# A change to a kernel

A Trainium2 kernel in Tile for eight cores. Each change is traced through the code before it is run; then its result is given, and at the end why.

## The inputs

From the reference program:

~~~python
D_MODEL = 1024
BATCH = 1
SEQ = 1024
DEPTH = 1
DEC_BATCH = 1
DEC_SEQ = 512
PAST_LEN = 128
MIX_WIDTH = D_MODEL
MLA_HEADS = 8
QK_NOPE = 64
QK_ROPE = 32
V_HEAD = 64
MLA_WIDTH = MLA_HEADS * V_HEAD
Q_LORA = 256
KV_LORA = 256
FNET_GROUPS = 4
FNET_WIDTH = MIX_WIDTH - MLA_WIDTH
FNET_GROUP_DIM = FNET_WIDTH // FNET_GROUPS
IN_COLS = Q_LORA + KV_LORA + QK_ROPE + FNET_WIDTH
D_FF = 2816
CONV_W = 3
ROPE_THETA = 10000.0
RMS_EPS = 1e-6
Q_BLOCK = 128
ATTN_SCALE = 1.0 / math.sqrt(QK_NOPE + QK_ROPE)
kernel_name = "hybrid_mla_fnet_convffn_encoder"
_drawn_inputs = setup_float32
def setup_float32(seed: int = 0) -> dict:
    key = jax.random.key(0)
    ks = jax.random.split(key, 20)
    f32 = jnp.float32
    def nrm(k, shape, fan_in):
        return jax.random.normal(k, shape, f32) * (fan_in ** -0.5)
    def gain(k, dim):
        return 1.0 + 0.02 * jax.random.normal(k, (DEPTH, dim), f32)
    return {
        "x_prompt": jax.random.normal(ks[0], (BATCH, SEQ, D_MODEL), f32),
        "x_sample": jax.random.normal(ks[1], (DEC_BATCH, DEC_SEQ, D_MODEL), f32),
        "g_pre_mix": gain(ks[2], D_MODEL),
        "w_in": nrm(ks[3], (DEPTH, D_MODEL, IN_COLS), D_MODEL),
        "g_q": gain(ks[4], Q_LORA),
        "w_uq": nrm(ks[5], (DEPTH, Q_LORA, MLA_HEADS * (QK_NOPE + QK_ROPE)), Q_LORA),
        "g_kv": gain(ks[6], KV_LORA),
        "w_ukv": nrm(ks[7], (DEPTH, KV_LORA, MLA_HEADS * (QK_NOPE + V_HEAD)), KV_LORA),
        "w_fnet": nrm(ks[8], (DEPTH, FNET_GROUPS, FNET_GROUP_DIM, FNET_GROUP_DIM), FNET_GROUP_DIM),
        "w_out": nrm(ks[9], (DEPTH, MIX_WIDTH, D_MODEL), MIX_WIDTH),
        "g_post_mix": gain(ks[10], D_MODEL),
        "g_pre_ffn": gain(ks[11], D_MODEL),
        "w_gate": nrm(ks[12], (DEPTH, D_MODEL, D_FF), D_MODEL),
        "w_up": nrm(ks[13], (DEPTH, D_MODEL, D_FF), D_MODEL),
        "conv_w": nrm(ks[14], (DEPTH, CONV_W, D_FF), CONV_W),
        "conv_b": 0.01 * jax.random.normal(ks[15], (DEPTH, D_FF), f32),
        "w_down": nrm(ks[16], (DEPTH, D_FF, D_MODEL), D_FF),
        "g_post_ffn": gain(ks[17], D_MODEL),
    }
def setup_float32(seed=0):
    import zlib
    import numpy as np
    out = dict(_drawn_inputs(seed))
    spreads = {}
    factors = {'g_pre_mix': 3.33,
     'g_q': 8.0,
     'g_kv': 8.0,
     'g_post_mix': 3.536,
     'g_pre_ffn': 3.388,
     'conv_b': 22.834,
     'g_post_ffn': 17.762}
    for name, (base, spread) in spreads.items():
        noise = np.random.default_rng([zlib.crc32(name.encode()), seed]).standard_normal(out[name].shape)
        drawn = base * np.exp(spread * noise) if base else spread * noise
        out[name] = __import__('jax').numpy.asarray(drawn.astype(out[name].dtype))
    for name, factor in factors.items():
        out[name] = (out[name] * factor).astype(out[name].dtype)
    return out
def setup_inputs():
    return {k: jnp.asarray(v).astype(jnp.bfloat16) for k, v in setup_float32(0).items()}
~~~

## The kernel

This version passes the check below.

~~~python
import math
import ml_dtypes
import numpy as np
import concourse.bass as bass
from concourse import mybir
from concourse.libnrt import PhysicalAddress, get_dma_mask_from_physical, logical_to_physical_core_id
BF = mybir.dt.bfloat16
FH = mybir.dt.float16
F32 = mybir.dt.float32
ALU = mybir.AluOpType
AF = mybir.ActivationFunctionType
AX = mybir.AxisListType
ALL = ("core_a", "core_b", "hbm")
GROUPS = [list(range(8))]
EPS = 1e-6
NF = 22
MSCALE = 256.0
def input_shard_spec():
    return {
        "x_prompt": (None, ALL, None),
        "x_sample": (None, ALL, None),
        "w_uq": (None, None, ALL),
        "w_ukv": (None, None, ALL),
    }
def _tables():
    l = np.arange(128)
    a = 2 * np.pi * (np.outer(l, l) % 128) / 128
    sc = 1 / math.sqrt(128)
    ident = np.eye(128)
    cst = np.concatenate([ident, np.cos(a) * sc, -np.sin(a) * sc], 1).astype(np.float16)
    tp = np.zeros((8, 128, 8, 256), np.float16)
    ts = np.zeros((8, 128, 8, 128), np.float16)
    for r in range(8):
        k = np.arange(r * 128, r * 128 + 128)
        s = np.arange(1024).reshape(8, 128)
        a = 2 * np.pi * ((s[:, :, None] * k) % 1024) / 1024
        tp[r, :, :, :128] = (np.cos(a) / 32).transpose(1, 0, 2)
        tp[r, :, :, 128:] = (np.sin(a) / 32).transpose(1, 0, 2)
        k = np.arange(r * 64, r * 64 + 64)
        s = np.arange(512).reshape(8, 64)
        a = 2 * np.pi * ((s[:, :, None] * k) % 512) / 512
        for h in range(2):
            ts[r, h * 64 : h * 64 + 64, :, :64] = (np.cos(a) / math.sqrt(512)).transpose(1, 0, 2)
            ts[r, h * 64 : h * 64 + 64, :, 64:] = (np.sin(a) / math.sqrt(512)).transpose(1, 0, 2)
    tp = tp.reshape(8 * 128, 2048)
    ts = ts.reshape(8 * 128, 1024)
    pos = np.arange(1024, dtype=np.float32)
    inv = 10000.0 ** (-np.arange(0, 32, 2, dtype=np.float32) / 32)
    ang = (pos[:, None] * inv[None, :]).astype(np.float32).T
    c, s = np.cos(ang), np.sin(ang)
    rope = np.concatenate([c, c, -s, s], 0).astype(np.float16)
    rope_all = rope
    rope = np.concatenate([np.concatenate([rope[:, r * 128 : r * 128 + 128], rope[:, r * 64 : r * 64 + 64]], 1) for r in range(8)], 0)
    j = np.arange(128)
    pair = (j[:, None] % 64 == j[None, :] % 64).astype(np.float32)
    return cst, tp, ts, rope, pair, rope_all
def kernel(tc, ins, outs):
    nc = tc.nc
    cst, tp, ts, rope, pair, rope_all = _tables()
    d_cst = nc.inline_tensor(cst, "t_cst")
    d_tp = nc.inline_tensor(tp, "t_tp")
    d_ts = nc.inline_tensor(ts, "t_ts")
    d_rope = nc.inline_tensor(rope, "t_rope")
    d_rall = nc.inline_tensor(rope_all, "t_rall")
    d_pair = nc.inline_tensor(pair, "t_pair")
    pid = nc.partition_id()
    V, S, G, T, Y = nc.vector, nc.scalar, nc.gpsimd, nc.tensor, nc.sync
    x_p, x_s = ins["x_prompt"][0], ins["x_sample"][0]
    w_in, w_out = ins["w_in"][0], ins["w_out"][0]
    SYNC = mybir.DependencyInfo(mybir.DependencyClass.Sync, mybir.DependencyReason.DATA)
    def after(a, b):
        tc.add_manual_dep(a.ins, b.ins.name, SYNC, reason="gate")
    PEE, ACE, DVE, PLE = mybir.EngineType.PE, mybir.EngineType.Activation, mybir.EngineType.DVE, mybir.EngineType.Pool
    with (
        tc.sbuf_pool(name="keep", bufs=1) as keep,
        tc.psum_pool(name="ps", bufs=1) as pp,
    ):
        def b1(name):
            return pp.tile([128, 512], F32, name=name, tag="b1", bufs=3)
        def b2(name):
            return pp.tile([128, 1024], F32, name=name, tag="b2", bufs=2)
        def bo(name):
            return pp.tile([128, 512], F32, name=name, tag="po", bufs=1)
        xr = keep.tile([128, 3, 512], BF, name="xr")
        gT = keep.tile([128, 108], F32, name="gT")
        gpm2 = keep.tile([128, 512], BF, name="gpm2")
        gpf2 = keep.tile([128, 512], BF, name="gpf2")
        cs = keep.tile([128, 384], FH, name="cs")
        pr = keep.tile([128, 128], F32, name="pr")
        eps = keep.tile([128, 1], F32, name="eps")
        ident = cs[:, 0:128]
        T9 = keep.tile([128, 9, 192], FH, name="T9")
        fT = keep.tile([128, 4, 192], FH, name="fT")
        x1 = keep.tile([128, 3, 512], F32, name="x1")
        h2 = keep.tile([128, 8, 196], FH, name="h2")
        hsend = keep.tile([128, 32], FH, name="hsend")
        hall = keep.tile([128, 10, 32], FH, name="hall")
        act = keep.tile([128, NF, 194], BF, name="act")
        wo = keep.tile([128, 8, 1024], BF, name="wo")
        wup = keep.tile([128, 8, 2816], BF, name="wup")
        scr = keep.tile([128, 1024], BF, name="scr")
        st = keep.tile([128, 32], F32, name="st")
        wz = keep.tile([128, 512], BF, name="wz")
        def rstd(dst, ssq, n, p=128):
            S.activation(dst, ssq, AF.Ln, scale=1.0 / n, bias=eps[0:p, :])
            S.activation(dst, dst, AF.Exp, scale=-0.5)
        def warm(n):
            d = bo("warm")
            for _ in range(n):
                T.matmul(d[:], wz[:, 0:128], wz[:], start=True, stop=True)
        with tc.sbuf_pool(name="early", bufs=1) as ea:
            xp = ea.tile([128, 1024], BF, name="xp")
            xs = ea.tile([64, 1024], BF, name="xs")
            win = ea.tile([128, 8, 1056], BF, name="win")
            gr = ea.tile([108, 128], BF, name="gr")
            wkr = ea.tile([128, 8, 64], BF, name="wkr")
            hT = ea.tile([128, 8, 192], FH, name="hT")
            lat = ea.tile([128, 4, 192], FH, name="lat")
            lqa = ea.tile([128, 8, 384], FH, name="lqa")
            lkv = ea.tile([128, 8, 384], FH, name="lkv")
            krs = ea.tile([128, 192], FH, name="krs")
            kall = ea.tile([128, 8, 192], FH, name="kall")
            qall = ea.tile([128, 8, 128], FH, name="qall")
            rpg = ea.tile([128, 1024], FH, name="rpg")
            ub = ea.tile([128, 768], FH, name="ub")
            uall = ea.tile([128, 8, 768], FH, name="uall")
            tpt = ea.tile([128, 8, 256], FH, name="tpt")
            tst = ea.tile([128, 8, 128], FH, name="tst")
            rpo = ea.tile([128, 192], FH, name="rpo")
            wq = ea.tile([128, 2, 128], BF, name="wq")
            wkv = ea.tile([128, 2, 128], BF, name="wkv")
            wf = ea.tile([128, 4, 128], BF, name="wf")
            M12 = ea.tile([128, 2, 512], FH, name="M12")
            qs = ea.tile([128, 512], FH, name="qs")
            ks = ea.tile([128, 512], FH, name="ks")
            va = ea.tile([128, 12, 65], FH, name="va")
            ones = ea.tile([128, 128], BF, name="ones")
            asrc = ea.tile([64, 8, 192], FH, name="asrc")
            GH = [ea.tile([128, 512], FH, name=f"GH{i}") for i in range(3)]
            sq = scr[:, 0:768].rearrange("p (a t) -> p a t", a=4)
            rsb = ea.tile([128, 2, 192], F32, name="rsb")
            xnp = ea.tile([128, 1024], FH, name="xnp")
            xns = ea.tile([64, 1024], FH, name="xns")
            idb = ea.tile([128, 128], BF, name="idb")
            gatet = ea.tile([128, 8], FH, name="gatet")
            rtk = ea.tile([128, 2, 192], FH, name="rtk")
            mx = ea.tile([128, 12], F32, name="mx")
            mh = ea.tile([128, 12], FH, name="mh")
            rc = ea.tile([128, 12], F32, name="rc")
            w3 = w_in.rearrange("(k p) n -> p k n", p=128)
            Y.dma_start(out=xp[:], in_=x_p)
            Y.dma_start(out=xs[:], in_=x_s)
            off = 0
            offs = {}
            Y.dma_start(out=cs[:], in_=d_cst[:, :])
            for n, cnt in (("g_pre_mix", 8), ("g_q", 2), ("g_kv", 2), ("g_pre_ffn", 8), ("conv_b", 22)):
                (Y if n == "g_pre_mix" else G).dma_start(out=gr[off : off + cnt, :], in_=ins[n][0].rearrange("(r c) -> r c", c=128))
                offs[n] = off
                off += cnt
            G.dma_start(out=gr[off : off + 66, :], in_=ins["conv_w"][0].rearrange("j (r c) -> (j r) c", c=128))
            offs["conv_w"] = off
            Y.dma_start(out=win[:, :, 256:544], in_=w3[:, :, 256:544])
            Y.dma_start(out=win[:, :, 0:256], in_=w3[:, :, 0:256])
            Y.dma_start(out=wkv[:], in_=ins["w_ukv"][0].rearrange("(c p) n -> p c n", p=128))
            Y.dma_start(out=wq[:, :, 0:96], in_=ins["w_uq"][0].rearrange("(c p) n -> p c n", p=128))
            Y.dma_start(out=rpo[64:128, :], in_=d_rope[bass.ds(pid * 64, 64), :])
            Y.dma_start(out=win[:, :, 544:1056], in_=w3[:, :, 544:1056])
            Y.dma_start(out=rpg[64:128, :], in_=d_rall[:, :])
            Y.dma_start(out=wf[:], in_=ins["w_fnet"][0].rearrange("g l d -> l g d"))
            with tc.manual_schedule(engines={PEE, ACE, DVE}):
                S.preload_act_table_set("natural_log_exp_and_others")
                V.memset(wz[:], 0.0)
                V.memset(eps[:], EPS)
                V.memset(ones[:], 1.0 / 256)
                G.memset(kall[96:128, :, :], MSCALE)
                G.memset(ks[96:128, :], MSCALE)
                G.memset(va[:, :, 64:65], 1.0)
                G.memset(act[:, :, 128:130], 0.0)
                G.memset(hall[:], 0.0)
                warm(10)
                S.activation(scr[:], xp[:], AF.Square, accum_out=st[:, 0:1])
                rstd(st[:, 0:1], st[:, 0:1], 1024)
                V.scalar_tensor_tensor(xns[:], xs[:], 1.0, xs[:], ALU.mult, ALU.mult, accum_out=st[0:64, 1:2])
                rstd(st[0:64, 1:2], st[0:64, 1:2], 1024, 64)
                V.tensor_copy(idb[:], ident)
                gps = b1("gps")
                gpsb = gps[:].bitcast(BF)
                V.tensor_scalar(xnp[:], xp[:], st[:, 0:1], None, ALU.mult)
                V.tensor_scalar(xns[:], xs[:], st[0:64, 1:2], None, ALU.mult)
                T.transpose(gpsb[:, 0:8], gr[0:8, :], idb[0:8, 0:8])
                V.tensor_copy(gT[:, 0:8], gpsb[:, 0:8])
                for xn, P, c0 in ((xnp, 128, 0), (xns, 64, 128)):
                    tps = b1("tps")
                    tv = tps[:].bitcast(FH).rearrange("p (k t) -> p k t", k=8)[:, :, 0:P]
                    for k in range(8):
                        T.transpose(tv[:, k, :], xn[:, k * 128 : (k + 1) * 128], cs[0:P, 0:P])
                    if P == 128:
                        V.tensor_tensor(hT[:, :, 0:128], tv, gT[:, 0:8].unsqueeze(2).to_broadcast([128, 8, 128]), ALU.mult)
                    else:
                        for k in range(4):
                            S.activation(hT[:, k, 128:192], tv[:, k, :], AF.Copy, scale=gT[:, k : k + 1])
                        V.tensor_tensor(hT[:, 4:8, 128:192], tv[:, 4:8, :], gT[:, 4:8].unsqueeze(2).to_broadcast([128, 4, 64]), ALU.mult)
                warm(4)
                G.tensor_copy(wkr[:, :, 0:32], win[:, :, 512:544])
                G.tensor_copy(wkr[:, :, 32:48], win[:, :, 528:544])
                G.tensor_copy(wkr[:, :, 48:64], win[:, :, 512:528])
                G.tensor_copy(wq[:, :, 96:112], wq[:, :, 80:96])
                G.tensor_copy(wq[:, :, 112:128], wq[:, :, 64:80])
                lps = {}
                def lat_mm(w, i):
                    if i == 0:
                        lps[w] = b1("pl")
                    for k in range(8):
                        T.matmul(lps[w][:, i * 192 : i * 192 + 192], win[:, k, (2 * w + i) * 128 : (2 * w + i) * 128 + 128],
                                 hT[:, k, :], start=k == 0, stop=k == 7)
                    if i == 1:
                        S.activation(sq[:, 2 * w : 2 * w + 2, :], lps[w][:, 0:384].rearrange("p (i t) -> p i t", i=2), AF.Square)
                def lat_norm(w):
                    ms = bo("ms")
                    for i in range(2):
                        T.matmul(ms[:, 0:192], ones[:], sq[:, 2 * w + i, :], start=i == 0, stop=i == 1)
                    rstd(rsb[:, w, :], ms[:, 0:192], 1)
                    for i in range(2):
                        V.scalar_tensor_tensor(lat[:, 2 * w + i, :], lps[w][:, i * 192 : i * 192 + 192],
                                               gT[:, 8 + 2 * w + i : 9 + 2 * w + i], rsb[:, w, :], ALU.mult, ALU.mult)
                gps1 = b1("gps1")
                gps1b = gps1[:].bitcast(BF)
                T.transpose(gps1b[:, 0:12], gr[0:12, :], idb[0:12, 0:12])
                V.tensor_copy(gT[:, 8:12], gps1b[:, 8:12])
            pTs, atk = {}, {}
            lkvv = lkv[:].rearrange("p r (c t) -> p r c t", c=2)
            lqav = lqa[:].rearrange("p r (c t) -> p r c t", c=2)
            def krope():
                pk = b1("pkr")
                for k in range(8):
                    T.matmul(pk[64:128, 0:192], wkr[:, k, :], hT[:, k, :], start=k == 0, stop=k == 7)
                V.tensor_tensor(rtk[64:128, 0, :], pk[64:128, 0:192], rpo[64:128, :], ALU.mult)
                V.tensor_tensor(krs[64:96, :], rtk[64:96, 0, :], rtk[96:128, 0, :], ALU.add)
            pus_ = {}
            def u_mm(k0, k1):
                if k0 == 0:
                    pus_["p"] = b2("pu")
                for k in range(k0, k1):
                    T.matmul(pus_["p"][:, 0:512], hT[:, k, 0:128], win[:, k, 544:1056], start=k == 0, stop=k == 7)
                if k1 == 8:
                    S.activation(ub[:, 0:512], pus_["p"][:, 0:512], AF.Copy)
            def us_mm():
                pus = b2("pus")
                for k in range(8):
                    for h in range(2):
                        T.matmul(pus[h * 64 : h * 64 + 64, 0:256], hT[:, k, 128:192],
                                 win[:, k, 544 + h * 256 : 800 + h * 256], start=k == 0, stop=k == 7)
                S.activation(ub[:, 512:768], pus[:, 0:256], AF.Copy)
            def gains():
                gps2 = b1("gps2")
                gps2b = gps2[:].bitcast(BF)
                T.transpose(gps2b[:, 0:108], gr[:], idb[0:108, 0:108])
                V.tensor_copy(gT[:, 12:108], gps2b[:, 12:108])
            def k_mm():
                pk = [b1("pkk"), b1("pkk")]
                for c in range(2):
                    for h in range(2):
                        T.matmul(pk[h][h * 64 : h * 64 + 64, :].rearrange("p (r t) -> p r t", r=4), wkv[:, c, 0:64],
                                 lkvv[:, h * 4 : h * 4 + 4, c, 0:128], start=c == 0, stop=c == 1)
                S.activation(kall[0:64, 0:4, 0:128], pk[0][0:64, :].rearrange("p (r t) -> p r t", r=4), AF.Copy)
                V.tensor_copy(kall[0:64, 4:8, 0:128], pk[1][64:128, :].rearrange("p (r t) -> p r t", r=4))
            def ks_mm():
                pk = b1("pks")
                for c in range(2):
                    T.matmul(pk[0:64, :].rearrange("p (r t) -> p r t", r=8), wkv[:, c, 0:64], lkvv[:, :, c, 128:192], start=c == 0, stop=c == 1)
                S.activation(ks[0:64, :], pk[0:64, :], AF.Copy)
            def v_mm():
                pvv = b2("pv")
                for r in range(8):
                    for c in range(2):
                        T.matmul(pvv[:, r * 64 : r * 64 + 64], lkvv[:, r, c, 0:128], wkv[:, c, 64:128], start=c == 0, stop=c == 1)
                S.activation(va[:, 0:8, 0:64], pvv[:, 0:512].rearrange("p (r d) -> p r d", r=8), AF.Copy)
            def vs_mm():
                pvv = b2("pvs")
                for r in range(8):
                    h = r % 2
                    for c in range(2):
                        T.matmul(pvv[h * 64 : h * 64 + 64, r // 2 * 64 : r // 2 * 64 + 64], lkvv[:, r, c, 128:192], wkv[:, c, 64:128],
                                 start=c == 0, stop=c == 1)
                S.activation(va[:, 8:12, 0:64], pvv[:, 0:256].rearrange("p (r d) -> p r d", r=4), AF.Copy)
            def q_mm(i):
                pn, pq = b1("pqn"), (bo if i == 1 else b1)("pqr")
                t = 8 if i == 2 else 4
                dst = qs if i == 2 else qall[:, 4 * i : 4 * i + 4, :].rearrange("p r t -> p (r t)")
                pos = slice(512 * (i % 2), 512 * (i % 2) + 512)
                for c in range(2):
                    rhs = lqav[:, :, c, 128:192] if i == 2 else lqav[:, 4 * i : 4 * i + 4, c, 0:128]
                    T.matmul(pq[64:128, :].rearrange("p (r t) -> p r t", r=t), wq[:, c, 64:128], rhs, start=c == 0, stop=c == 1)
                    T.matmul(pn[0:64, :].rearrange("p (r t) -> p r t", r=t), wq[:, c, 0:64], rhs, start=c == 0, stop=c == 1)
                rtq = ea.tile([128, 512], FH, name="rtq", bufs=2)
                V.tensor_tensor(rtq[64:128, :], pq[64:128, :], rpg[64:128, pos], ALU.mult)
                S.activation(dst[0:64, :], pn[0:64, :], AF.Copy)
                V.tensor_tensor(dst[64:96, :], rtq[64:96, :], rtq[96:128, :], ALU.add)
            def pass1(j):
                s1 = b2("s1")
                for h in range(2):
                    T.matmul(s1[:, h * 512 : h * 512 + 512].rearrange("p (r t) -> p r t", r=4), qall[0:96, j, :],
                             kall[0:96, h * 4 : h * 4 + 4, 0:128], start=True, stop=True)
                V.reduce_max(mx[:, j : j + 1], s1[:], AX.X)
            def pass1s(i):
                s1 = b2("s1s")
                for h in range(2):
                    T.matmul(s1[:, h * 512 : h * 512 + 512], qs[0:96, (2 * i + h) * 128 : (2 * i + h) * 128 + 128], ks[0:96, :], start=True, stop=True)
                V.reduce_max(mx[:, 8 + 2 * i : 10 + 2 * i], s1[:].rearrange("p (h k) -> p h k", h=2), AX.X)
            def m12():
                for i in range(2):
                    pm = b1("pm12")
                    T.matmul(pm[:], cs[:, 128 + i * 128 : 256 + i * 128], wf[:].rearrange("l g d -> l (g d)"), start=True, stop=True)
                    S.activation(M12[:, i, :], pm[:], AF.Copy)
            qn = lambda ch: 2 if ch < 4 else 4
            def mhs(ch):
                j = ch * 2
                V.tensor_scalar(mh[:, j : j + qn(ch)], mx[:, j : j + qn(ch)], -1.0 / MSCALE, None, ALU.mult)
            def maxrow(ch):
                pr96 = bo("pr96")
                for qt in range(qn(ch)):
                    T.matmul(pr96[96:97, qt * 128 : qt * 128 + 128], mh[:, ch * 2 + qt : ch * 2 + qt + 1], ident, start=True, stop=True, tile_position=(0, 96))
                if ch < 4:
                    S.activation(qall[96:97, 2 * ch : 2 * ch + 2, :], pr96[96:97, 0:256].rearrange("p (r t) -> p r t", r=2), AF.Copy)
                else:
                    S.activation(qs[96:97, :], pr96[96:97, :], AF.Copy)
            s2s = {}
            def pass2s_mm(i):
                s2s[i] = b2("s2s")
                for j in range(2):
                    kt = 2 * i + j
                    T.matmul(s2s[i][:, j * 512 : j * 512 + 512], ks[0:97, kt * 128 : kt * 128 + 128], qs[0:97, :], start=True, stop=True)
            def pass2s_exp(i):
                if i == 0:
                    pTs[4] = ea.tile([128, 4, 512], FH, name="pT", tag="pT", bufs=3)
                S.activation(pTs[4][:, 2 * i : 2 * i + 2, :].rearrange("p k q -> p (k q)"), s2s[i][:], AF.Exp, scale=1.0 / math.sqrt(96.0))
            def pass2(ch, i):
                if i == 0:
                    pTs[ch] = ea.tile([128, 8, 256], FH, name="pT", tag="pT", bufs=3)
                s2 = b1("s2")
                for j in range(2):
                    T.matmul(s2[:, j * 256 : j * 256 + 256].rearrange("p (r t) -> p r t", r=2), kall[0:97, 2 * i + j, 0:128],
                             qall[0:97, 2 * ch : 2 * ch + 2, :], start=True, stop=True)
                S.activation(pTs[ch][:, 2 * i : 2 * i + 2, :].rearrange("p k q -> p (k q)"), s2[:], AF.Exp, scale=1.0 / math.sqrt(96.0))
            def pv(ch):
                kn = 8 if ch < 4 else 4
                n = qn(ch)
                po = bo("po")
                for qt in range(n):
                    for kt in range(kn):
                        T.matmul(po[:, qt * 65 : qt * 65 + 65], pTs[ch][:, kt, qt * 128 : qt * 128 + 128],
                                 va[:, (8 if ch == 4 else 0) + kt, :], start=kt == 0, stop=kt == kn - 1)
                pov = po[:, 0 : n * 65].rearrange("p (q d) -> p q d", d=65)
                rcv = rc[:, ch * 2 : ch * 2 + n].unsqueeze(2)
                V.reciprocal(rcv, pov[:, :, 64:65])
                atk[ch] = ea.tile([128, n, 64], FH, name="atk", tag=f"atk{n}", bufs=6 - n)
                V.tensor_tensor(atk[ch][:], pov[:, :, 0:64], rcv.to_broadcast([128, n, 64]), ALU.mult)
            def tr(c0, c1):
                pt = bo("pt")
                tiles = [(ch, qt) for ch in range(c0, c1) for qt in range(qn(ch))]
                ptv = pt[0:64, 0 : len(tiles) * 64].bitcast(FH)
                for i, (ch, qt) in enumerate(tiles):
                    T.transpose(ptv[:, i * 128 : i * 128 + 128], atk[ch][:, qt, :], ident)
                if c0 < 4:
                    V.tensor_copy(asrc[:, 2 * c0 : 2 * c1, 0:128], ptv.rearrange("p (r t) -> p r t", t=128))
                else:
                    V.tensor_copy(asrc[:, :, 128:192], ptv.rearrange("p (r t) -> p r t", r=8))
            pgs = {}
            def fa(part, g0, g1):
                if g0 == 0:
                    pgs[part] = b1("pg")
                for g in range(g0, g1):
                    for r in range(8):
                        T.matmul(pgs[part][:, g * 128 : g * 128 + 128].rearrange("p (a t) -> p a t", a=2), uall[:, r, g * 128 : g * 128 + 128],
                                 tpt[:, r, :].rearrange("p (a t) -> p a t", a=2)[:, :, part * 64 : part * 64 + 64], start=r == 0, stop=r == 7)
            def fa_out(part):
                S.activation(GH[part][:], pgs[part][:, 0:512], AF.Copy)
            def fas(g):
                if g == 0:
                    pgs["s"] = b2("pgs")
                pg = pgs["s"]
                for r in range(8):
                    for h in range(2):
                        T.matmul(pg[:, h * 512 + g * 128 : h * 512 + g * 128 + 128], uall[h * 64 : h * 64 + 64, r, 512 + g * 128 : 640 + g * 128],
                                 tst[h * 64 : h * 64 + 64, r, :], start=r == 0, stop=r == 7)
            def fas_out():
                S.activation(GH[2][:].rearrange("p (h n) -> p h n", h=2), pgs["s"][:].rearrange("p (h n) -> p h n", h=2)[:, :, 0:256], AF.Copy)
            def fb(part):
                pf = (bo if part == 2 else b1)("pf")
                for g in range(4):
                    for i in range(2):
                        T.matmul(pf[:, g * 64 : g * 64 + 64], M12[:, i, g * 128 : g * 128 + 128], GH[part][:, g * 128 + i * 64 : g * 128 + i * 64 + 64],
                                 start=i == 0, stop=i == 1)
                V.tensor_copy(fT[:, :, part * 64 : part * 64 + 64], pf[:, 0:256].rearrange("p (g t) -> p g t", g=4))
            def a2a(c, d):
                with tc.collective(replica_groups=GROUPS, shared_outs=[T9[0:64, 1:9, c:d], T9[64:128, 0:8, c:d]], sems=1) as cc:
                    (rv,) = cc.sems
                    i1 = cc.remote_dma_broadcast_einops(T9[0:64, 1:9, c:d], asrc[:, :, c:d], remote_sem=rv, rearrange="R p S f -> S p R f")
                    i2 = cc.remote_dma_broadcast_einops(T9[64:128, 0:8, c:d], asrc[:, :, c:d], remote_sem=rv, rearrange="R p S f -> S p R f")
                    cc.wait_inc(rv, i1 + i2, acquire=[T9[:, :, c:d]])
            lh = lambda k, a, b: T9[:, 2 * k + 1, a:b] if k < 4 else fT[:, k - 4, a:b]
            A0 = (0, 64, 130)
            H0 = (1, 65, 131)
            gpre = gT[:, 12:20]
            def sq_sum(src, c):
                S.activation(scr[:, 0:512], src, AF.Square, accum_out=st[:, c : c + 1])
            def pair_sum(c, p2):
                T.matmul(p2, pr[:], st[:, c : c + 1], start=True, stop=True)
            pms, sbs, hns, tms = {}, {}, {}, {}
            def mix(g, k0, k1):
                if k0 == 0:
                    pms[g] = b1("pm")
                for k in range(k0, k1):
                    for h in range(2):
                        T.matmul(pms[g][h * 64 : h * 64 + 64, :], lh(k, g * 64, g * 64 + 64), wo[:, k, h * 512 : h * 512 + 512],
                                 start=k == 0, stop=k == 7)
            def sA(g):
                sq_sum(pms[g][:], 2 + 4 * g)
            def pA(g):
                sbs["a", g] = bo("sba")[:, 0:1]
                pair_sum(2 + 4 * g, sbs["a", g])
            def rA(g):
                rstd(st[:, 3 + 4 * g : 4 + 4 * g], sbs["a", g], 1024)
            def tA(g):
                tms[g] = ea.tile([128, 512], F32, name="tmp", bufs=2)
                V.tensor_tensor(tms[g][:], pms[g][:], gpm2[:], ALU.mult)
            def resid(g):
                V.scalar_tensor_tensor(x1[:, g, :], tms[g][:], st[:, 3 + 4 * g : 4 + 4 * g], xr[:, g, :], ALU.mult, ALU.add)
            def sB(g):
                sq_sum(x1[:, g, :], 4 + 4 * g)
            def pB(g):
                sbs["b", g] = bo("sbb")[:, 0:1]
                pair_sum(4 + 4 * g, sbs["b", g])
            def rB(g):
                rstd(st[:, 5 + 4 * g : 6 + 4 * g], sbs["b", g], 1024)
            def hnorm(g):
                hns[g] = ea.tile([128, 512], FH, name="hn", bufs=2)
                V.tensor_scalar(hns[g][:], x1[:, g, :], st[:, 5 + 4 * g : 6 + 4 * g], None, ALU.mult)
            def trans(g):
                if g == 0:
                    sbs["t"] = b2("sbt")
                tv = sbs["t"][:].bitcast(FH)[:, g * 512 : g * 512 + 512].rearrange("p (j h t) -> p j h t", j=4, h=2)
                for j in range(4):
                    T.transpose(tv[:, j].rearrange("p h t -> p (h t)"), hns[g][:, j * 128 : j * 128 + 128], ident)
                V.tensor_tensor(h2[:, :, H0[g] : H0[g] + 64].rearrange("p (h j) t -> p j h t", h=2), tv,
                                gpre.rearrange("p (h j) -> p j h", h=2).unsqueeze(3).to_broadcast([128, 4, 2, 64]), ALU.mult)
            pus2, pue = {}, {}
            def up(g, f0, f1):
                for f in range(f0, f1):
                    if f % 8 == 0:
                        pus2[g] = b1("pu2")
                    for k in range(8):
                        T.matmul(pus2[g][:, (f % 8) * 64 : (f % 8) * 64 + 64], wup[:, k, f * 128 : f * 128 + 128], h2[:, k, H0[g] : H0[g] + 64],
                                 start=k == 0, stop=k == 7)
                    pue[g, f // 8] = pus2[g]
            def upo(g, i):
                n = min(8, NF - 8 * i)
                S.activation(act[:, 8 * i : 8 * i + n, A0[g] : A0[g] + 64], pue[g, i][:, 0 : n * 64].rearrange("p (f t) -> p f t", t=64), AF.Copy)
            with tc.manual_schedule(engines={PEE, ACE, DVE, PLE}):
                with tc.collective(replica_groups=GROUPS, shared_outs=[lkv[:], kall[64:96, :, :], lqa[:], uall[:]], sems=4) as cc:
                    s_kv, s_kr, s_q, s_u = cc.sems
                    ag = "R p f -> S p R f"
                    lat_mm(1, 0)
                    lat_mm(1, 1)
                    lat_mm(0, 0)
                    lat_norm(1)
                    i_kv = cc.remote_dma_broadcast_einops(lkv[:], lat[:, 2:4, :].rearrange("p c t -> p (c t)"), remote_sem=s_kv, repeat=ag)
                    lat_mm(0, 1)
                    krope()
                    i_kr = cc.remote_dma_broadcast_einops(kall[64:96, :, :], krs[64:96, :], remote_sem=s_kr, repeat=ag)
                    lat_norm(0)
                    i_q = cc.remote_dma_broadcast_einops(lqa[:], lat[:, 0:2, :].rearrange("p c t -> p (c t)"), remote_sem=s_q, repeat=ag)
                    u_mm(0, 8)
                    us_mm()
                    i_u = cc.remote_dma_broadcast_einops(uall[:], ub[:], remote_sem=s_u, repeat=ag)
                    cc.wait_inc(s_kv, i_kv, acquire=[lkv[:]])
                    cc.wait_inc(s_kr, i_kr, acquire=[kall[64:96, :, :]])
                    G.tensor_copy(ks[64:96, :].rearrange("p (r t) -> p r t", r=8), kall[64:96, :, 128:192])
                    gains()
                    m12()
                    k_mm()
                    ks_mm()
                    v_mm()
                    vs_mm()
                    cc.wait_inc(s_q, i_q, acquire=[lqa[:]])
                    q_mm(0)
                    q_mm(1)
                    warm(3)
                    cc.wait_inc(s_u, i_u, acquire=[uall[:]])
                gate1 = G.tensor_copy(gatet[:, 0:1], uall[:, 7, 0:1])
                wup3 = ins["w_up"][0].rearrange("(k p) n -> p k n", p=128)
                after(Y.dma_start(out=tpt[:].rearrange("p r k -> p (r k)"), in_=d_tp[bass.ds(pid * 128, 128), :]), gate1)
                after(Y.dma_start(out=tst[:].rearrange("p r k -> p (r k)"), in_=d_ts[bass.ds(pid * 128, 128), :]), gate1)
                after(Y.dma_start(out=wo[:], in_=w_out.rearrange("(k p) n -> p k n", p=128)), gate1)
                gm = ins["g_post_mix"]
                gf = ins["g_post_ffn"]
                after(Y.dma_start(out=pr[:], in_=d_pair[:, :]), gate1)
                for h in range(2):
                    after(Y.dma_start(out=xr[h * 64 : h * 64 + 64, 0:2, :], in_=x_p[:, h * 512 : h * 512 + 512].rearrange("(g t) n -> t g n", t=64)), gate1)
                    after(Y.dma_start(out=xr[h * 64 : h * 64 + 64, 2, :], in_=x_s[:, h * 512 : h * 512 + 512]), gate1)
                    after(Y.dma_start(out=gpm2[h * 64 : h * 64 + 64, :], in_=gm[0:1, h * 512 : h * 512 + 512].to_broadcast([64, 512])), gate1)
                for c in range(2):
                    after(Y.dma_start(out=wup[:, :, c * 256 : c * 256 + 256], in_=wup3[:, :, c * 256 : c * 256 + 256]), gate1)
                pass1(0)
                pass1(1)
                mhs(0)
                warm(2)
                pass1(2)
                warm(2)
                maxrow(0)
                pass1(3)
                mhs(1)
                pass2(0, 0)
                pass2(0, 1)
                pass1(4)
                pass2(0, 2)
                pass2(0, 3)
                maxrow(1)
                pass1(5)
                mhs(2)
                pass2(1, 0)
                pass2(1, 1)
                pv(0)
                pass1(6)
                maxrow(2)
                pass2(1, 2)
                pass2(1, 3)
                pass1(7)
                mhs(3)
                pass2(2, 0)
                pass2(2, 1)
                pv(1)
                q_mm(2)
                pass2(2, 2)
                pass2(2, 3)
                maxrow(3)
                fa(0, 0, 1)
                pass1s(0)
                pass2(3, 0)
                pass2(3, 1)
                pv(2)
                pass2(3, 2)
                pass2(3, 3)
                tr(0, 2)
                fa(0, 1, 2)
                pv(3)
                tr(2, 4)
                pass1s(1)
                mhs(4)
                a2a(0, 128)
                gate2 = G.tensor_copy(gatet[:, 1:2], T9[:, 4, 0:1])
                wups = []
                for c in range(2, 11):
                    wups.append(Y.dma_start(out=wup[:, :, c * 256 : c * 256 + 256], in_=wup3[:, :, c * 256 : c * 256 + 256]))
                    after(wups[-1], wups[-4] if len(wups) > 3 else gate2)
                for h in range(2):
                    after(Y.dma_start(out=gpf2[h * 64 : h * 64 + 64, :], in_=gf[0:1, h * 512 : h * 512 + 512].to_broadcast([64, 512])), wups[-2])
                fa(0, 2, 4)
                maxrow(4)
                fa_out(0)
                fa(1, 0, 1)
                mix(0, 0, 4)
                fb(0)
                pass2s_mm(0)
                pass2s_exp(0)
                mix(0, 4, 8)
                sA(0)
                pass2s_mm(1)
                pass2s_exp(1)
                fa(1, 1, 2)
                tA(0)
                pA(0)
                rA(0)
                resid(0)
                fa(1, 2, 3)
                pv(4)
                sB(0)
                fa(1, 3, 4)
                fa_out(1)
                tr(4, 5)
                a2a(128, 192)
                mix(1, 0, 4)
                fb(1)
                fas(0)
                pB(0)
                rB(0)
                mix(1, 4, 8)
                hnorm(0)
                sA(1)
                fas(1)
                fas_out()
                trans(0)
                tA(1)
                pA(1)
                rA(1)
                resid(1)
                mix(2, 0, 4)
                fb(2)
                up(0, 0, 2)
                sB(1)
                mix(2, 4, 8)
                pB(1)
                rB(1)
                sA(2)
                hnorm(1)
                up(0, 2, 6)
                tA(2)
                pA(2)
                rA(2)
                resid(2)
                up(0, 6, 8)
                upo(0, 0)
                trans(1)
                up(0, 8, 13)
                sB(2)
                pB(2)
                rB(2)
                hnorm(2)
                up(0, 13, 16)
                upo(0, 1)
                up(0, 16, NF)
                upo(0, 2)
                S.preload_act_table_set("gelu_apprx_tanh_and_others")
                trans(2)
                for g in (1, 2):
                    for i in range(3):
                        up(g, 8 * i, min(NF, 8 * i + 8))
                        upo(g, i)
        with tc.sbuf_pool(name="late", bufs=1, reuse_waits="tile") as la:
            wga = la.tile([128, 8, 2816], BF, name="wga")
            wga3 = ins["w_gate"][0].rearrange("(k p) n -> p k n", p=128)
            for c in range(11):
                wups.append(Y.dma_start(out=wga[:, :, c * 256 : c * 256 + 256], in_=wga3[:, :, c * 256 : c * 256 + 256]))
                after(wups[-1], wups[-4])
            wd = la.tile([128, NF, 1024], BF, name="wd")
            wd3 = ins["w_down"][0].rearrange("(f p) n -> p f n", p=128)
            for f in range(0, NF, 2):
                wups.append(Y.dma_start(out=wd[:, f : f + 2, :], in_=wd3[:, f : f + 2, :]))
                after(wups[-1], wups[-4])
            hs = hsend[:].rearrange("p (k e) -> p k e", e=4)
            for e, c in enumerate((1, 128, 131, 194)):
                G.tensor_copy(hs[:, :, e : e + 1], h2[:, :, c : c + 1])
            with tc.collective(replica_groups=GROUPS, shared_outs=[hall[:, 1:9, :]], sems=1) as cc:
                (rv,) = cc.sems
                inc = cc.remote_dma_broadcast_einops(hall[:, 1:9, :], hsend[:], remote_sem=rv, repeat="R p f -> S p R f")
                cc.wait_inc(rv, inc, acquire=[hall[:]])
            hv = hall[:].rearrange("p r (k e) -> p r k e", e=4)
            for c, d, e in ((0, 0, 1), (129, 2, 0), (130, 0, 3), (195, 2, 2)):
                V.tensor_copy(h2[:, :, c : c + 1], hv[:, bass.ds(pid + d, 1), :, e : e + 1].rearrange("p r k e -> p (r k) e"))
            cw = lambda j, f: gT[:, offs["conv_w"] + j * 22 + f : offs["conv_w"] + j * 22 + f + 1]
            cb = lambda f: gT[:, offs["conv_b"] + f : offs["conv_b"] + f + 1]
            o0 = outs[0][0].rearrange("(r g t) n -> g t r n", g=2, t=64)
            o1 = outs[1][0].rearrange("(r t) n -> t r n", t=64)
            cvs, ges = {}, {}
            def gate_a(f):
                pg2 = (bo if f % 4 == 3 else b1)("pg2")
                for k in range(8):
                    T.matmul(pg2[:, 0:196], wga[:, k, f * 128 : f * 128 + 128], h2[:, k, :], start=k == 0, stop=k == 7)
                cv = cvs[f] = la.tile([128, 194], F32, name="cv", bufs=3)
                S.activation(cv[:], pg2[:, 1:195], AF.Identity, scale=cw(1, f), bias=cb(f))
                V.scalar_tensor_tensor(cv[:], pg2[:, 0:194], cw(0, f), cv[:], ALU.mult, ALU.add)
                V.scalar_tensor_tensor(cv[:], pg2[:, 2:196], cw(2, f), cv[:], ALU.mult, ALU.add)
            def gate_b(f):
                ge = la.tile([128, 194], BF, name="ge", bufs=3)
                S.activation(ge[:], cvs[f][:], AF.Gelu_apprx_tanh)
                G.tensor_tensor(act[:, f, :], ge[:], act[:, f, :], ALU.mult)
            with tc.manual_schedule(engines={PEE, ACE, DVE}):
                for f in range(NF):
                    gate_a(f)
                    if f:
                        gate_b(f - 1)
                gate_b(NF - 1)
                S.preload_act_table_set("natural_log_exp_and_others")
                pds = {}
                def down(g, f0, f1):
                    if f0 == 0:
                        pds[g] = b2("pd")
                    for f in range(f0, f1):
                        for h in range(2):
                            T.matmul(pds[g][h * 64 : h * 64 + 64, 0:512], act[:, f, A0[g] : A0[g] + 64], wd[:, f, h * 512 : h * 512 + 512],
                                     start=f == 0, stop=f == NF - 1)
                def finish(g):
                    pd = pds[g]
                    tmp = la.tile([128, 512], F32, name="tmp", bufs=2)
                    yb = la.tile([128, 2, 256], BF, name="yb", bufs=3)
                    c = 14 + 2 * g
                    p2 = bo("p2")
                    sq_sum(pd[:, 0:512], c)
                    pair_sum(c, p2[:, 0:1])
                    rstd(st[:, c + 1 : c + 2], p2[:, 0:1], 1024)
                    ya = wup[:].rearrange("p k n -> p (k n)")[:, g * 4096 : g * 4096 + 4096].rearrange("p (c r n) -> p c r n", r=8, c=2)
                    V.tensor_tensor(tmp[:], pd[:, 0:512], gpf2[:], ALU.mult)
                    for i in range(2):
                        n = slice(i * 256, i * 256 + 256)
                        V.scalar_tensor_tensor(yb[:, i, :], tmp[:, n], st[:, c + 1 : c + 2], x1[:, g, n], ALU.mult, ALU.add)
                    with tc.collective(replica_groups=GROUPS, shared_outs=[ya], sems=2, stream=f"y{g}") as cc:
                        for arm in tc.SwitchCoreId([mybir.EngineType.Pool]):
                            rank = arm.logical % 8
                            base = arm.logical - rank
                            phys = [logical_to_physical_core_id(base + q, arm.node_id_4, trn_type="TRN2") for q in range(8)]
                            to = PhysicalAddress.from_phys(phys[0], node_id=arm.node_id_4)
                            masks = [get_dma_mask_from_physical(q, phys[0]) for q in phys]
                            for i in range(2):
                                cc.remote_dma(ya[:, i, rank, :], yb[:, i, :], remote_sem=cc.sems[i], pid=to.pnc, routing_id=to.rid, dma_engine_mask=masks[rank])
                            if rank == 0:
                                for i in range(2):
                                    cc.wait_inc(cc.sems[i], sum(bin(m).count("1") for m in masks), acquire=[ya[:, i]])
                    for i in range(2):
                        for h in range(2):
                            a0 = h * 512 + i * 256
                            Y.dma_start(out=(o0[g] if g < 2 else o1)[:, :, a0 : a0 + 256], in_=ya[h * 64 : h * 64 + 64, i])
                down(0, 0, NF)
                down(1, 0, 4)
                finish(0)
                down(1, 4, NF)
                down(2, 0, 4)
                finish(1)
                down(2, 4, NF)
                finish(2)
~~~

## The check

Each version is built for the chip and then run in the instruction-level simulator with its race detector on. The run must end, and the outputs must be finite and agree with the reference within bounds. A version can fail by a data race, a semaphore race, a deadlock, NaN or inf, wrong values, a read of memory that it has not written, or a refusal by the build. The simulator fills memory that was never written with NaN and refuses most reads of bytes that still belong to an earlier tile. Tile gives a tile its slot at its first write; tiles of one tag take their slots in the order in which the code first writes them, while other ready work may be reordered; a deadlock over slots is found when the kernel is built.

## Change 1, to the kernel above

~~~diff
--- before.py
+++ after.py
@@ -104,10 +104,10 @@
         def rstd(dst, ssq, n, p=128):
             S.activation(dst, ssq, AF.Ln, scale=1.0 / n, bias=eps[0:p, :])
             S.activation(dst, dst, AF.Exp, scale=-0.5)
-        def warm(n):
-            d = bo("warm")
+        def warm(n, bank=bo):
+            d = bank("warm")
             for _ in range(n):
-                T.matmul(d[:], wz[:, 0:128], wz[:], start=True, stop=True)
+                T.matmul(d[:, 0:512], wz[:, 0:128], wz[:], start=True, stop=True)
         with tc.sbuf_pool(name="early", bufs=1) as ea:
             xp = ea.tile([128, 1024], BF, name="xp")
             xs = ea.tile([64, 1024], BF, name="xs")
@@ -292,10 +292,20 @@
                     rhs = lqav[:, :, c, 128:192] if i == 2 else lqav[:, 4 * i : 4 * i + 4, c, 0:128]
                     T.matmul(pq[64:128, :].rearrange("p (r t) -> p r t", r=t), wq[:, c, 64:128], rhs, start=c == 0, stop=c == 1)
                     T.matmul(pn[0:64, :].rearrange("p (r t) -> p r t", r=t), wq[:, c, 0:64], rhs, start=c == 0, stop=c == 1)
-                rtq = ea.tile([128, 512], FH, name="rtq", bufs=2)
-                V.tensor_tensor(rtq[64:128, :], pq[64:128, :], rpg[64:128, pos], ALU.mult)
-                S.activation(dst[0:64, :], pn[0:64, :], AF.Copy)
-                V.tensor_tensor(dst[64:96, :], rtq[64:96, :], rtq[96:128, :], ALU.add)
+                rtq = ea.tile([128, 512], FH, name="rtq", bufs=3)
+                if i == 0:
+                    V.tensor_tensor(rtq[64:128, :], pq[64:128, :], rpg[64:128, pos], ALU.mult)
+                    S.activation(dst[0:64, :], pn[0:64, :], AF.Copy)
+                else:
+                    qraw = ea.tile([128, 512], F32, name="qraw", bufs=2)
+                    S.activation(qraw[64:128, :], pq[64:128, :], AF.Copy)
+                    G.tensor_tensor(rtq[64:128, :], qraw[64:128, :], rpg[64:128, pos], ALU.mult)
+                    S.activation(dst[0:64, :], pn[0:64, :], AF.Copy)
+                qadd[i] = (dst[64:96, :], rtq)
+            qadd = {}
+            def q_add(i):
+                dst, rtq = qadd[i]
+                V.tensor_tensor(dst, rtq[64:96, :], rtq[96:128, :], ALU.add)
             def pass1(j):
                 s1 = b2("s1")
                 for h in range(2):
@@ -484,8 +494,10 @@
                     vs_mm()
                     cc.wait_inc(s_q, i_q, acquire=[lqa[:]])
                     q_mm(0)
+                    q_add(0)
                     q_mm(1)
-                    warm(3)
+                    q_mm(2)
+                    warm(1, b2)
                     cc.wait_inc(s_u, i_u, acquire=[uall[:]])
                 gate1 = G.tensor_copy(gatet[:, 0:1], uall[:, 7, 0:1])
                 wup3 = ins["w_up"][0].rearrange("(k p) n -> p k n", p=128)
@@ -510,6 +522,7 @@
                 maxrow(0)
                 pass1(3)
                 mhs(1)
+                q_add(1)
                 pass2(0, 0)
                 pass2(0, 1)
                 pass1(4)
@@ -530,12 +543,10 @@
                 pass2(2, 0)
                 pass2(2, 1)
                 pv(1)
-                q_mm(2)
                 pass2(2, 2)
                 pass2(2, 3)
                 maxrow(3)
                 fa(0, 0, 1)
-                pass1s(0)
                 pass2(3, 0)
                 pass2(3, 1)
                 pv(2)
@@ -544,6 +555,8 @@
                 tr(0, 2)
                 fa(0, 1, 2)
                 pv(3)
+                q_add(2)
+                pass1s(0)
                 tr(2, 4)
                 pass1s(1)
                 mhs(4)
@@ -556,31 +569,30 @@
                 for h in range(2):
                     after(Y.dma_start(out=gpf2[h * 64 : h * 64 + 64, :], in_=gf[0:1, h * 512 : h * 512 + 512].to_broadcast([64, 512])), wups[-2])
                 fa(0, 2, 4)
-                maxrow(4)
                 fa_out(0)
                 fa(1, 0, 1)
                 mix(0, 0, 4)
+                maxrow(4)
                 fb(0)
+                fa(1, 1, 2)
+                mix(0, 4, 8)
+                sA(0)
+                tA(0)
                 pass2s_mm(0)
                 pass2s_exp(0)
-                mix(0, 4, 8)
-                sA(0)
                 pass2s_mm(1)
-                pass2s_exp(1)
-                fa(1, 1, 2)
-                tA(0)
                 pA(0)
                 rA(0)
+                pass2s_exp(1)
                 resid(0)
-                fa(1, 2, 3)
+                fa(1, 2, 4)
+                fa_out(1)
+                sB(0)
+                mix(1, 0, 4)
                 pv(4)
-                sB(0)
-                fa(1, 3, 4)
-                fa_out(1)
+                fb(1)
                 tr(4, 5)
                 a2a(128, 192)
-                mix(1, 0, 4)
-                fb(1)
                 fas(0)
                 pB(0)
                 rB(0)
~~~

### Trace

1. The hunks in order.
   - `warm(n, bank=bo)`: tag "po" or another, columns 0:512.
   - `q_mm`: `rtq` goes from 2 to 3 buffers. For i = 1, 2 a new F32 `qraw` (bufs=2), an ACT copy out of `pq` and a Pool multiply. The closing add moves to `q_add(i)` through `qadd`.
   - The collective body gains `q_add(0)`, `q_mm(2)` and `warm(1, b2)`; `warm(3)` goes.
   - `q_add(1)` comes after `mhs(1)`.
   - `q_mm(2)` and `pass1s(0)` leave their old places.
   - `q_add(2)` and `pass1s(0)` come after `pv(3)`.
   - The tail after `fa(0, 2, 4)` is reordered: `maxrow(4)`, `fa(1,…)`, `mix`, `pass2s_*`, `tA`, `pv(4)`, `fb(1)`; `mix(1,0,4)` now precedes `a2a(128, 192)`.

2. `warm(1, b2)`. The b2 tile is [128,1024] F32, two banks; `d[:, 0:512]` is 2048 bytes, one bank, so the matmul is legal. `wz` is memset. Nobody reads the tile, so its slot frees after the PE write. The earlier b2 tiles `pv` and `pvs` are drained by ACT copies before it. For `bo`, 0:512 is the whole tile.

3. Names. `qadd = {}` is bound after `def q_mm` but in the same function, before the first call, so the closure finds it. `q_add(0)` follows `q_mm(0)`, and likewise for 1 and 2.

4. Operands of the new path. The ACT copy reads PSUM `pq[64:128]` and writes SBUF `qraw[64:128]`. Pool's `G.tensor_tensor(rtq[64:128, :], qraw[64:128, :], rpg[64:128, pos], ALU.mult)` has three SBUF operands on the same partitions, so the Trainium skill's ban on GpSimd touching PSUM is respected. `pos` for i=2 is 0:512 and for i=1 is 512:1024; the shapes are [64,512]. `rpg` arrives by DMA on rows 64:128. The values match the old multiply, since `qraw` stays F32.

5. Does SBUF still fit? Growth is 1024 + 2·2048 = 5120 bytes a partition. The sum of `keep`: xr 3072, gT 432, gpm2 and gpf2 2048, cs 768, pr 512, eps 4, T9 3456, fT 1536, x1 6144, h2 3136, hsend 64, hall 640, act 8536, wo 16384, wup 45056, scr 2048, st 128, wz 1024: 94988. The `early` fixed tiles, from xp to rc, come to 87968 (win 16896, uall 12288, lqa and lkv 6144 each, the rest smaller). The rotating ones: rtq 3072, qraw 4096, pT 12288, atk 1024 + 1024, tmp 4096, hn 2048: 27648. Total 210604. The limit is about 208 KiB, about 212,800 bytes, so about 2,200 bytes remain. Rounding each small tile up to 32 bytes costs about 116. The sum fits, narrowly. `late` replaces `early` and is smaller.

6. PSUM slots at `q_mm`. Tag b1 in order: `pks`, the two of q0, the `pqn` of q1, the two of q2. With three slots, q1's replaces `pks` (drained by ACT), and q2's two replace q0's, one read by VectorE and one by ACT, both earlier in their streams. q1's `pqr` sits in "po" and is freed by the `qraw` copy. The next "po" user is `warm(2)` after `mhs(0)`. No cycle.

7. Pool order. This block's manual schedule includes PLE. Pool runs the `ks[64:96]` copy, the two `rtq` multiplies, then `gate1`. Each multiply needs ACT and PE work printed before `wait_inc(s_u, …)`; `i_u` was also issued earlier. Could a multiply wait on something behind the s_u wait? Its inputs are `lqa` (after s_q), `wq` and `rpg`, so no.

8. Who writes `qall` and `qs` before their readers? `q_add(0)` fills `qall[64:96, 0:4]`; `pass1(0..3)` and `pass2(0, …)` use j = 0..3. `q_add(1)` fills 4:8 and precedes `pass1(4)`. `q_add(2)` fills `qs[64:96]` and precedes `pass1s(0)`; rows 0:64 come from ACT in `q_mm(2)`. Row 96 comes from `maxrow(4)`, ahead of `pass2s_mm(0)`. Three `rtq` buffers hold three live tiles, with no reuse.

9. The add still takes two SBUF inputs from quadrants 2 and 3. The Trainium skill warns that such an instruction can hang with a later unordered VectorE one. Tile inserts the wait for those later instructions, wherever the add stands outside `tile_critical`; none is printed here.

10. `mx`: `pass1s(0)` writes 8:10, `pass1s(1)` 10:12, then `mhs(4)` reads 8:12. On VectorE: `pv(3)`, `q_add(2)`, a reduce, the `tr(2,4)` copy, a reduce, `mhs(4)`. PE issues the same sequence, so neither overtakes the other.

11. The reordered tail, tag b1. `pg0` is freed by `fa_out(0)`. `pg1` opens, `pm0` opens, `pf0` takes the third slot and VectorE frees it. `mix(0,4,8)` finishes, and `sA(0)` and `tA(0)` free `pm0`. `fa(1,2,4)` and `fa_out(1)` free `pg1`. `pm1` and the second `pf` then have slots. At most three are live.

12. Tag "po": `tr(2,4)`, `pr96`, `sba`, `po` of `pv(4)`, `pt`, `sbb`, each drained before the next by a reader whose inputs are earlier. `rA(0)` frees `sba`. b2: `s2s0` and `s2s1`, both freed by exps before `fas(0)` and `trans(0)`.

13. Cross-engine cycle? ACT: pr96 copy, sA(0), exp 0, rA(0), exp 1, fa_out(1), sB(0). PE: pA(0) needs sA(0); pv(4) needs exp 1; fb(1) needs fa_out(1). VectorE: tA(0), resid(0) after rA(0), then pv(4), the fb(1) copy, the tr copy. All edges point backward in the text.

14. Accumulation. Each `fa` column group runs r = 0..7 without another group opening in its bank; the `mix` halves use different quadrants. So no `first_mm` clears an open sum.

15. `mix(1, 0, 4)` reads T9 columns 64:128, delivered by `a2a(0, 128)`; the second exchange writes 128:192. The remaining `mix(1,4,8)` reads `fT`, which `fb(1)` has filled. Even a wait of the second exchange on that read points backward.

16. Weighing. Nothing fails on the printed order. The riskiest new access is `q_add` reading Pool's `rtq`; it has its own buffer and a tracked dependence. The tight SBUF sum of step 5 is the remaining doubt. A pass is forecast.

Verdict before the run: it passes the check (chance of passing: 85 in 100).

### Result

The version passed the check.

## Why change 1 passed

A near version read memory that it had not written, or went out of bounds:

~~~text
concourse.bass_interp.WorkerFailure: Worker process crashed during simulation: 1 (exit code 1), 2 (exit code 1), 3 (exit code 1), 4 (exit code 1), 5 (exit code 1), 6 (exit code 1), 7 (exit code 1), 8 (exit code 1)
Worker 1 raised RuntimeError: Attempt to read data for sbuf tensor qall_140 (id: 36) accessed memory that's partially uninitialized
(The other workers' errors are in this exception's `raised`, and on stderr.)
~~~

From that version to this one:

~~~diff
--- before.py
+++ after.py
@@ -523,4 +523,5 @@
                 pass1(3)
                 mhs(1)
+                q_add(1)
                 pass2(0, 0)
                 pass2(0, 1)
@@ -529,5 +530,4 @@
                 pass2(0, 3)
                 maxrow(1)
-                q_add(1)
                 pass1(5)
                 mhs(2)
~~~

The easiest place to break is the delayed second half of `q_mm(1)`. `q_mm(1)` itself fills only `qall[0:64, 4:8]`, by the ACT copy into `dst[0:64, :]`. Rows 64:96 of those four blocks get their first bytes from `q_add(1)`, and the first reader is `pass1(4)`, whose matmul takes `qall[0:96, j, :]` with j = 4.

In this version `q_add(1)` stands directly after `mhs(1)`, ahead of `pass1(4)`, so the read depends on the write. In the near version it stood after `maxrow(1)`, behind `pass1(4)`. Rows 0:64 were then written and rows 64:96 were not, which fits the "partially uninitialized" read of `qall_140`. The message names the tensor but not the reader; the code does, since `pass1(4)` is the only reader of blocks 4:8 between the two positions.

The rule comes from the check: memory must be written before it is read. The dependency follows the order in which the code traces the accesses, so a write placed after the read can only wait for that read.

The other delayed adds hold too. `q_add(0)` precedes `pass1(0)`, and `q_add(2)` precedes `pass1s(0)`, the first reader of `qs[64:96]`.

The trace in hindsight. Step 8 decided it: "`q_add(1)` fills 4:8 and precedes `pass1(4)`" is the order that the near version broke. The recount of step 5 gives 94988 + 87968 + 27648 = 210604 bytes, about 2,200 under the limit of about 212,800. The pass settles the doubt about space left in step 16, and for this build and simulation the slot and cycle questions of steps 6, 7 and 11 to 13. Step 9's quadrant hazard rests on the stated automatic wait; whether a chip runs it cleanly is not run.

To carry over. When the closing part of a producer is split off and called later, list which partitions and blocks it alone writes, and check that the call stands before the first reader of each of them, here `pass1(4)` for blocks 4:8 of `qall`.
